# A change to a kernel

A Trainium2 kernel in Tile for eight cores. Each change is traced through the code before it is run; then its result is given, and at the end why.

## The inputs

From the reference program:

~~~python
D_MODEL = 1024
BATCH = 1
SEQ = 512
DEPTH = 2
N_MIXERS = 2
N_HGRN_LAYERS = (DEPTH + 1) // 2
N_ATTN_LAYERS = DEPTH // 2
HGRN_EXPAND = 128
HGRN_HEADS = D_MODEL // HGRN_EXPAND
HGRN_HEAD_K = HGRN_EXPAND
HGRN_HEAD_V = D_MODEL // HGRN_HEADS
HGRN_CHUNK = 32
ATTN_HEAD_DIM = 64
ATTN_HEADS = D_MODEL // (2 * ATTN_HEAD_DIM)
ATTN_BLOCK = 128
ROPE_THETA = 10000.0
MOE_GROUPS = 4
MOE_EXPERTS_PER_GROUP = 8
MOE_EXPERTS = MOE_GROUPS * MOE_EXPERTS_PER_GROUP
MOE_TOP_K = 2
MOE_FF = D_MODEL // 2
MOE_BLOCK = 256
DEEPNORM_ALPHA = (2 * DEPTH) ** 0.25
DEEPNORM_BETA = (8 * DEPTH) ** -0.25
NORM_EPS = 1e-5
kernel_name = "hybrid_hgrn2_diffattn_hmoe_deepnorm"
_drawn_inputs = setup_float32
def setup_float32(seed: int = 0) -> dict:
    key = jax.random.key(0)
    ks = jax.random.split(key, 24)
    D, F, E = D_MODEL, MOE_FF, MOE_EXPERTS
    nrm = lambda k, shape, s: jax.random.normal(k, shape, jnp.float32) * s
    hgrn_w_in = nrm(ks[6], (N_HGRN_LAYERS, D, 4 * D), D ** -0.5)
    hgrn_w_in = hgrn_w_in.at[:, :, 2 * D:3 * D].multiply(DEEPNORM_BETA)
    attn_w_in = nrm(ks[10], (N_ATTN_LAYERS, D, 3 * D), D ** -0.5)
    attn_w_in = attn_w_in.at[:, :, 2 * D:].multiply(DEEPNORM_BETA)
    return {
        "x": nrm(ks[0], (BATCH, SEQ, D), 1.0),
        "c": nrm(ks[1], (BATCH, D), 1.0),
        "ada_w": nrm(ks[2], (DEPTH, D, 6 * D), 0.5 * D ** -0.5),
        "ada_b": nrm(ks[3], (DEPTH, 6 * D), 0.02),
        "ln_g": 1.0 + nrm(ks[4], (DEPTH, 2, D), 0.02),
        "ln_b": nrm(ks[5], (DEPTH, 2, D), 0.02),
        "hgrn_w_in": hgrn_w_in,
        "hgrn_w_out": nrm(ks[7], (N_HGRN_LAYERS, D, D), DEEPNORM_BETA * D ** -0.5),
        "hgrn_lb": nrm(ks[8], (N_HGRN_LAYERS, HGRN_HEADS * HGRN_HEAD_K), 0.5),
        "hgrn_norm_w": 1.0 + nrm(ks[9], (N_HGRN_LAYERS, HGRN_HEAD_V), 0.02),
        "attn_w_in": attn_w_in,
        "attn_w_out": nrm(ks[11], (N_ATTN_LAYERS, D, D), DEEPNORM_BETA * D ** -0.5),
        "attn_lambda": nrm(ks[12], (N_ATTN_LAYERS, 4, ATTN_HEAD_DIM), 0.1),
        "attn_subln_w": 1.0 + nrm(ks[13], (N_ATTN_LAYERS, 2 * ATTN_HEAD_DIM), 0.02),
        "router_g_w": nrm(ks[14], (DEPTH, D, MOE_GROUPS), D ** -0.5),
        "router_g_b": nrm(ks[15], (DEPTH, MOE_GROUPS), 0.01),
        "router_e_w": nrm(ks[16], (DEPTH, D, E), D ** -0.5),
        "router_e_b": nrm(ks[17], (DEPTH, E), 0.01),
        "moe_w1": nrm(ks[18], (DEPTH, E, D, F), D ** -0.5),
        "moe_w3": nrm(ks[19], (DEPTH, E, D, F), D ** -0.5),
        "moe_w2": nrm(ks[20], (DEPTH, E, F, D), DEEPNORM_BETA * F ** -0.5),
    }
def setup_float32(seed=0):
    import zlib
    import numpy as np
    out = dict(_drawn_inputs(seed))
    spreads = {}
    factors = {'ada_b': 4.767,
     'hgrn_norm_w': 146.846,
     'attn_lambda': 8.0,
     'attn_subln_w': 110.116,
     'router_g_b': 198.155,
     'router_e_b': 168.593}
    for name, (base, spread) in spreads.items():
        noise = np.random.default_rng([zlib.crc32(name.encode()), seed]).standard_normal(out[name].shape)
        drawn = base * np.exp(spread * noise) if base else spread * noise
        out[name] = __import__('jax').numpy.asarray(drawn.astype(out[name].dtype))
    for name, factor in factors.items():
        out[name] = (out[name] * factor).astype(out[name].dtype)
    return out
def setup_inputs():
    return {k: jnp.asarray(v).astype(jnp.bfloat16) for k, v in setup_float32(0).items()}
~~~

## The kernel

This version passes the check below. Parts that the changes do not touch are left out, as marked.

~~~python
import math
import numpy as np
import ml_dtypes
from concourse import mybir
import concourse.bass as bass
from concourse.dve_ops import TENSOR_MUL_SAT
from concourse.kernels.custom_comms.mesh import tile_mesh_allgather_device, tile_mesh_alltoall_device
AF = mybir.ActivationFunctionType
ALU = mybir.AluOpType
AX = mybir.AxisListType
BF = mybir.dt.bfloat16
F32 = mybir.dt.float32
I32 = mybir.dt.int32
F16 = mybir.dt.float16
G = [list(range(8))]
# ... lines 16 to 27 left out
def _consts():
    parts, off = [], {}
    pos = 0
    def add(name, a):
# ... lines 32 to 35 left out
        parts.append(a)
    add("ident", np.eye(128))
# ... lines 38 to 59 left out
def kernel(tc, ins, outs):
    E = mybir.EngineType
    order = tc.manual_schedule(engines={E.PE, E.Activation, E.DVE, E.SP, E.Pool})
    order.__enter__()
    _body(tc, ins, outs, order)
def _body(tc, ins, outs, order):
    nc = tc.nc
    V, S_, T, GP = nc.vector, nc.scalar, nc.tensor, nc.gpsimd
    cnp, coff = _consts()
    NC0 = 256
    cdram = nc.inline_tensor(cnp, name="consts")
# ... lines 71 to 73 left out
    with tc.sbuf_pool(name="sb", bufs=1) as sb, tc.sbuf_pool(name="ex", bufs=4) as ex:
        pid = nc.partition_id()
        consts = sb.tile([128, cnp.shape[1]], BF, name="consts_sb")
        def C(name):
            o, n = coff[name]
            return consts[:, o:o + n]
        ident = C("ident")
        ones = C("ones")
        onesf = sb.tile([128, 128], F32, name="onesf")
        GP.memset(onesf[:], 1.0)
        iota1 = sb.tile([128, 512], F16, name="iota1")
        GP.iota(iota1[:], [[1, 512]], base=1, channel_multiplier=0, allow_small_or_imprecise_dtypes=True)
        mod = sb.tile([128, 96], F32, name="mod")
        modK = sb.tile([128, 2, 2, 8], F32, name="modK")
        vA = sb.tile([128, 66], F32, name="vA")
        vK = sb.tile([128, 2, 4, 8], F32, name="vK")
# ... lines 90 to 92 left out
        for i in range(2):
            GP.memset(wrb[i][:, :, 4:8], 0.0)
            GP.memset(rb[i][:, 4:8], -3.0e38)
        slotid = sb.tile([128, 4], F32, name="slotid")
# ... lines 97 to 99 left out
        PT = sb.tile([128, 4, 512], BF, name="PT", tag="PT")
# ... lines 101 to 110 left out
        def bc(v, n=64):
            return v.unsqueeze(2).to_broadcast([128, 8, n])
        ewt = {}
        eslice = bass.ds
        paced, depth = [], [2]
        junk = sb.tile([1, 64], BF, name="junk")
# ... lines 117 to 123 stand in the diff
                nc.sync.dma_start(out=junk[:, j:j + 1], in_=paced[-depth[0]])
            nc.sync.dma_start(out=out, in_=in_)
            paced.append(probe)
        def gate(ap):
            nc.sync.dma_start(out=(junk if ap.dtype == BF else junk32)[0:1, 0:1], in_=ap)
        def bcast_ag(cc, k, out, in_, pat, **kw):
            return cc.remote_dma_broadcast_einops(out, in_, remote_sem=cc.sems[k], repeat=pat, **kw)
        def load_up(i, g):
# ... lines 132 to 136 left out
            for a in range(0, 4, 2):
                e = bass.ds(h4 + (g * 8 + a), 2)
                pdma(w1[:, a:a + 2, :, :].rearrange("p e k f -> p e (k f)"), ins["moe_w1"][i, e, :, :].rearrange("e (p k) f -> p e (k f)", p=128), w1[0:1, a, 0, 0:1])
                pdma(w3[:, a:a + 2, :, :].rearrange("p e k f -> p e (k f)"), ins["moe_w3"][i, e, :, :].rearrange("e (p k) f -> p e (k f)", p=128), w3[0:1, a, 0, 0:1])
        def load_down(i, g):
            h4 = (pid & 1) * 4
            w2 = ewt[i, g][2]
            for a in range(0, 4, 2):
                e = bass.ds(h4 + (g * 8 + a), 2)
                pdma(w2[:, a:a + 2, :], ins["moe_w2"][i, e, :, :].rearrange("e f d -> f e d"), w2[0:1, a, 0:1])
        HV = []
        def half(r, dt):
            if dt == 0:
                HV.append((sb.tile([128, 8, 64], BF, name="rbf", tag="rbf"), sb.tile([128, 8, 64], BF, name="sqb", tag="sqb")))
# ... lines 151 to 155 left out
        def warm(ps, n, tag="warm"):
            wp = ps.tile([128, 256], F32, name="warm", tag=tag)
            for _ in range(n):
                T.matmul(wp[:], ident, consts[:, 0:256], start=True, stop=True)
        with tc.sbuf_pool(name="hpo", bufs=1) as ho:
# ... lines 161 to 164 left out
            with tc.sbuf_pool(name="ip", bufs=1) as ip:
                c_sb = ip.tile([128, 1], BF, name="c_sb")
                nc.sync.dma_start(out=c_sb[:], in_=ins["c"][0, :].rearrange("(p o) -> p o", o=1))
                nc.scalar.dma_start(out=consts[:, 0:NC0], in_=cdram[:, 0:NC0])
                aw = {}
                def load_aw(i, a):
                    aw[i, a] = ho.tile([128, 2048], BF, name="aw", tag="aw", bufs=3)
                    nc.sync.dma_start(out=aw[i, a][:], in_=ins["ada_w"][i, :, a * 2048:(a + 1) * 2048])
                load_aw(0, 0)
                x_sb = ex.tile([128, 4, 1024], BF, name="x_sb", tag="w2")
                for q in range(4):
                    nc.sync.dma_start(out=x_sb[:, q, :], in_=ins["x"][0, q * 128:(q + 1) * 128, :])
                vecB = ip.tile([96, 128], BF, name="vecB")
                nc.sync.dma_start(out=vecB[:], in_=ins["ada_b"][:, :].rearrange("i (t p) -> (i t) p", p=128))
# ... lines 179 to 186 left out
                V.tensor_tensor(cond[:, 1:2], cf[:], cond[:, 0:1], op=ALU.subtract)
                def modpart(mps, lhs, out):
# ... lines 189 to 193 left out
                    S_.copy(hi[:, :n], p[:, :n, 0])
                    V.tensor_tensor(out, hi[:, :n], p[:, :n, 1], op=ALU.add)
                def std(i, a, j0=0, j1=16):
                    return [aw[i, a][:, j * 128:(j + 1) * 128] for j in range(j0, j1)]
                def alt(i, a, off):
                    v = aw[i, a][:, off:off + 1024].rearrange("r (p k) -> r k p", k=8)
                    return [v[:, k, :] for k in range(8)]
# ... lines 201 to 207 stand in the diff
                    nc.sync.dma_start(out=win[:, :, s, :], in_=ins["hgrn_w_in"][0, :, bass.ds(pid * 128 + s * 1024, 128)].rearrange("(k p) f -> p k f", p=128))
                nc.sync.dma_start(out=consts[:, NC0:], in_=cdram[:, NC0:])
                vecA = ip.tile([66, 128], BF, name="vecA")
                nc.sync.dma_start(out=vecA[64:65, :], in_=ins["hgrn_norm_w"][:, :])
                nc.sync.dma_start(out=vecA[65:66, :], in_=ins["attn_subln_w"][:, :])
                nc.sync.dma_start(out=vecA[0:32, :], in_=ins["ln_g"][:, :, :].rearrange("i j (t p) -> (i j t) p", p=128))
                nc.sync.dma_start(out=vecA[32:64, :], in_=ins["ln_b"][:, :, :].rearrange("i j (t p) -> (i j t) p", p=128))
                load_aw(0, 1)
                load_aw(0, 2)
                nc.sync.dma_start(out=slotid[:], in_=sdram[:, :])
                def load_small(i):
                    nc.sync.dma_start(out=vKb[:, i, 0:2, :], in_=ins["ada_b"][i, 3072:5120].rearrange("(c p k) -> p c k", c=2, p=128))
                    nc.sync.dma_start(out=vKb[:, i, 2, :], in_=ins["ln_g"][i, 0, :].rearrange("(p k) -> p k", p=128))
                    nc.sync.dma_start(out=vKb[:, i, 3, :], in_=ins["ln_b"][i, 0, :].rearrange("(p k) -> p k", p=128))
                    nc.sync.dma_start(out=wrb[i][:, :, 0:4], in_=ins["router_g_w"][i, :, :].rearrange("(k p) f -> p k f", p=128))
                    nc.sync.dma_start(out=wrb[i][:, :, 8:40], in_=ins["router_e_w"][i, :, :].rearrange("(k p) f -> p k f", p=128))
                    nc.sync.dma_start(out=rb[i][:, 0:4], in_=ins["router_g_b"][i:i + 1, :].partition_broadcast(64))
                    nc.sync.dma_start(out=rb[i][:, 8:40], in_=ins["router_e_b"][i:i + 1, :].partition_broadcast(64))
# ... lines 226 to 228 left out
                for q in range(4):
                    for h in range(2):
                        p = ps.tile([128, 4, 128], BF, name="xtp", tag=("xtp", "pj")[h], bufs=(2, 3)[h])
                        for a in range(4):
                            dt = h * 4 + a
                            T.transpose(p[:, a, :], x_sb[:, q, dt * 128:(dt + 1) * 128], ident)
                        if h:
                            V.tensor_copy(xT[:, 4:8, q * 128:(q + 1) * 128], p[:])
                        else:
                            S_.copy(xT[:, 0:4, q * 128:(q + 1) * 128], p[:])
                vB = sb.tile([128, 96], F32, name="vB")
                pv2 = ps.tile([128, 96], BF, name="pv2", tag="pv")
                T.transpose(pv2[:], vecB[:], ident[0:96, 0:96])
                V.tensor_copy(vB[:], pv2[:])
                V.tensor_reduce(mod[:, 0:16], mAall[:].rearrange("p r f -> p f r"), axis=AX.X, op=ALU.add)
                V.tensor_tensor(mod[:, 0:16], mod[:, 0:16], vB[:, 0:16], op=ALU.add)
                V.tensor_scalar(mod[:, 8:16], mod[:, 8:16], 1.0, None, op0=ALU.add)
                for dt in range(8):
                    if dt % 3 == 2:
                        S_.activation(hT[:, dt, :], xT[:, dt, :], AF.Identity, bias=mod[:, dt:dt + 1], scale=mod[:, 8 + dt:9 + dt])
# ... lines 249 to 261 left out
                V.tensor_scalar(xoA[:], xT[:, :, bass.ds(pid * 64, 64)], ALPHA, None, op0=ALU.mult)
                qp = proj(0)
                qb = ho.tile([128, 512], BF, name="qb", tag="qb")
                S_.copy(qb[:], qp[:])
# ... lines 266 to 272 left out
                S_.copy(vb[:], vp[:])
# ... lines 274 to 279 left out
                V.tensor_tensor(ad[:], pd[:], ident.unsqueeze(1).to_broadcast([128, 4, 128]), op=ALU.mult)
                pv = ps.tile([128, 66], BF, name="pv", tag="pv")
                T.transpose(pv[:], vecA[:], ident[0:66, 0:66])
                S_.copy(vA[:], pv[:])
# ... lines 284 to 294 left out
                def finish_mod_v(i):
                    if i == 0:
                        V.tensor_reduce(mBs[:, 0:48], mB0all[:].rearrange("p r f -> p f r"), axis=AX.X, op=ALU.add)
                    else:
                        V.tensor_reduce(mBs[:, 48:112], mB1all[:].rearrange("p r f -> p f r"), axis=AX.X, op=ALU.add)
                def finish_mod_p(i):
                    for dst, so, n in (((16, 0, 16), (32, 24, 16)), ((48, 48, 16), (64, 64, 16), (80, 88, 16)))[i]:
                        GP.tensor_tensor(mod[:, dst:dst + n], mBs[:, so:so + n], vB[:, dst:dst + n], op=ALU.add)
                    for o in ((32,), (56, 80))[i]:
                        GP.tensor_scalar(mod[:, o:o + 8], mod[:, o:o + 8], 1.0, None, op0=ALU.add)
                    GP.tensor_copy(vK[:, i], vKb[:, i])
                    for c, so in (((0, 16), (1, 40)), ((0, 80), (1, 104)))[i]:
                        GP.tensor_tensor(modK[:, i, c, :], mBs[:, so:so + 8], vK[:, i, c, :], op=ALU.add)
                    GP.tensor_scalar(modK[:, i, 1, :], modK[:, i, 1, :], 1.0, None, op0=ALU.add)
            Ks, Wp, cs, bb = [], [], [], []
            def combine(a, b, sc, sh, nm):
                A = sb.tile([128, 8], F32, name=nm + "A")
                B = sb.tile([128, 8], F32, name=nm + "B")
                GP.tensor_tensor(A[:], a, sc, op=ALU.mult)
                GP.tensor_tensor(B[:], b, sc, op=ALU.mult)
                GP.tensor_tensor(B[:], B[:], sh, op=ALU.add)
                return A, B
            def combineA(a, b, nm):
                A = sb.tile([128, 8], F32, name=nm + "A")
                B = sb.tile([128, 8], F32, name=nm + "B")
                GP.tensor_scalar(A[:], a, ALPHA, None, op0=ALU.mult)
                GP.tensor_scalar(B[:], b, ALPHA, None, op0=ALU.mult)
# ... lines 322 to 344 stand in the diff
                b_ = sb.tile([64, 40], F32, name="bb%d" % i)
                V.tensor_copy(c_[:], pr_[:, 0, :])
                V.tensor_tensor(b_[:], pr_[:, 1, :], rb[i][:], op=ALU.add)
                cs.append(c_)
                bb.append(b_)
            if True:
# ... lines 351 to 353 left out
                for k in range(0, 4, 2):
                    pdma(wout[0][k // 4][:, k % 4:k % 4 + 2, :], ins["hgrn_w_out"][0, k * 128:(k + 2) * 128, :].rearrange("(k p) f -> p k f", p=128), wout[0][k // 4][0:1, k % 4, 0:1])
                load_aw(1, 1)
                load_aw(1, 2)
                for k in range(4, 8, 2):
                    pdma(wout[0][k // 4][:, k % 4:k % 4 + 2, :], ins["hgrn_w_out"][0, k * 128:(k + 2) * 128, :].rearrange("(k p) f -> p k f", p=128), wout[0][k // 4][0:1, k % 4, 0:1])
                nc.sync.dma_start(out=lp[:], in_=ins["attn_lambda"][0:1, :, :].rearrange("o a b -> o (a b)").partition_broadcast(128))
                if True:
                    for q in range(4):
                        T.matmul(oT[:, q * 128:(q + 1) * 128], vb[:, q, :], ad[:, q, :], start=(q == 0), stop=False, skip_group_check=True)
                    b0 = tc.collective(replica_groups=G, shared_outs=[mB0all[:]], sems=1)
# ... lines 365 to 370 stand in the diff
                        QV = QQ[:].rearrange("p (q n two h) -> p q n two h", q=4, two=2, h=h)
                        KV = KK[:].rearrange("p (q n two h) -> p q n two h", q=4, two=2, h=h)
# ... lines 373 to 378 stand in the diff
                            T.matmul(OV[:, q, :, 1, :], vb[:, q, :], al[:, q, :], start=False, stop=False, skip_group_check=True)
                        FV = F[:].rearrange("p (n two) -> p n two", two=2)
                        nb = 256 // h
                        Q2 = QQ[:].rearrange("p (n two h) -> p n two h", two=2, h=h)[:, :, 1, :]
                        K2 = KK[:].rearrange("p (n two h) -> p n two h", two=2, h=h)[:, :, 0, :]
                        V.tensor_tensor(Q2, Q2, FV[:, :, 0].unsqueeze(2).to_broadcast([128, nb, h]), op=ALU.mult)
                        GP.tensor_tensor(K2, K2, FV[:, :, 1].unsqueeze(2).to_broadcast([128, nb, h]), op=ALU.mult)
# ... lines 386 to 391 left out
                        if li == 3:
                            hi0 = ho.tile([128, 48], F32, name="hi", tag="hi", bufs=2)
                            S_.copy(hi0[:], mp_[:, :, 0])
                            V.tensor_tensor(mB0[:], hi0[:], mp_[:, :, 1], op=ALU.add)
                        if li == 4:
                            bcast_ag(c0, 0, mB0all[:], mB0[:], "R p f -> S p R f")
# ... lines 398 to 401 left out
                    S_.copy(a1[:], p1[:])
# ... lines 403 to 410 left out
                    S_.copy(a2[:], p2[:])
# ... lines 412 to 421 left out
                    for hh in range(2):
                        hs = slice(hh * 256, hh * 256 + 256)
                        S_.activation(sq[:, hs], oT[:, hs], AF.Square)
                        ss = ps.tile([128, 256], F32, name="ss", tag="xtp", bufs=2)
                        T.matmul(ss[:], ones, sq[:, hs], start=True, stop=True)
                        sss.append(ss)
                    mats = std(1, 0) + std(1, 1) + alt(1, 1, 1024) + std(1, 2) + alt(1, 2, 0)
# ... lines 429 to 435 stand in the diff
                        S_.activation(rs[:, hs], rs[:, hs], AF.Exp, scale=-0.5)
                        V.tensor_tensor(gw[:, hs], gw[:, hs], rs[:, hs], op=ALU.mult)
                        V.tensor_tensor(og[:, hs], oT[:, hs], gw[:, hs], op=ALU.mult)
# ... lines 439 to 444 stand in the diff
                def outproj(i, og, wo, xoA, r, nwarm):
                    oall = sb.tile([128, 8, 64], BF, name="oall", tag="oall")
                    so = [oall[:]] + ([mB1all[:]] if i == 0 else [])
                    with tc.collective(replica_groups=G, shared_outs=so, sems=len(so)) as cc:
                        inc = cc.remote_dma_broadcast_einops(oall[:], og[:].rearrange("p (s f) -> p s f", s=8), remote_sem=cc.sems[0], rearrange="R p S f -> S p R f")
                        if i == 0:
                            bcast_ag(cc, 1, mB1all[:], mB1[:], "R p f -> S p R f")
# ... lines 452 to 469 left out
        def ln_rows(ps, r, halves, W=None):
# ... lines 471 to 477 left out
            for k in range(8):
                T.transpose(tr[k // 4][:, k % 4 * 128:k % 4 * 128 + 128], rbf[:, k, :], ident)
            if W is not None:
                st2 = ps.tile([64, 40], F32, name="st2", tag="st2")
                for k in range(8):
                    T.matmul(st2[:, 0:40], r[:, k, :], W[:, k, :], start=(k == 0), stop=(k == 7))
# ... lines 484 to 486 left out
            mu, m2, va, rs, nm = (sm[:, j:j + 1] for j in range(5))
            V.tensor_scalar(mu, st[:, 36:37], 1.0 / 1024, None, op0=ALU.mult)
            V.tensor_tensor(m2, mu, mu, op=ALU.mult)
            V.scalar_tensor_tensor(va, st[:, 37:38], 1.0 / 1024, m2, op0=ALU.mult, op1=ALU.subtract)
# ... lines 491 to 493 left out
            V.scalar_tensor_tensor(nm, mu, -1.0, rs, op0=ALU.mult, op1=ALU.mult)
            return tr, st2, mu, rs, nm
        def norm_rows(tr, mu, rs, nm):
            zr = sb.tile([64, 1024], BF, name="zr", tag="zr")
            S_.activation(zr[:, 0:512], tr[0][:], AF.Identity, bias=nm, scale=rs)
            V.tensor_scalar(zr[:, 512:1024], tr[1][:], mu, rs, op0=ALU.subtract, op1=ALU.mult)
            return zr
# ... lines 501 to 507 stand in the diff
                    tr, lg, mu, rs, nm = ln_rows(ps, r, HV[-1], Wp[i])
                    zr = norm_rows(tr, mu, rs, nm)
                    zinc = bcast_ag(cc, 0, zall[:], zr[:], "R (q p) f -> S (R p) q f", sizes={"q": 4})
                    L = sb.tile([64, 40], F32, name="L", tag="L")
                    t_ = sb.tile([64, 40], F32, name="t_", tag="t_")
                    V.scalar_tensor_tensor(t_[:], cs[i][:], nm, bb[i][:], op0=ALU.mult, op1=ALU.add)
# ... lines 514 to 521 left out
                    V.tensor_scalar(goh[:], iota1[0:64, 0:4], gif[:], None, op0=ALU.is_equal)
                    V.tensor_scalar(wt[:, 12:16], iota1[0:64, 0:4], gif[:], None, op0=ALU.is_gt)
# ... lines 524 to 528 left out
                    S_.activation(ge[:], L[:, 0:4], AF.Exp, bias=gn[:], accum_out=gsum[:])
                    es = sb.tile([64, 4, 8], F32, name="es", tag="es")
                    V.tensor_tensor(es[:], L[:, 8:40].rearrange("p (g c) -> p g c", g=4), goh[:].unsqueeze(2).to_broadcast([64, 4, 8]), op=ALU.mult)
                    el = sb.tile([64, 8], F32, name="el", tag="el")
                    V.tensor_reduce(el[:], es[:].rearrange("p g c -> p c g"), axis=AX.X, op=ALU.add)
# ... lines 534 to 542 left out
                    V.reduce_sum(den[:], pw[:], axis=AX.X)
# ... lines 544 to 546 left out
                    winc = bcast_ag(cc, 1, wall[:], wt[:], "R (q p) f -> S (R p) q f", sizes={"q": 4})
                    if i == 0:
                        finish_mod_v(1)
                    cc.wait_inc(cc.sems[0], zinc, acquire=[zall[:]])
# ... lines 551 to 557 left out
                else:
# ... lines 559 to 562 left out
                    for s in range(3):
                        pdma(awin[:, :, s, :], ins["attn_w_in"][0, :, bass.ds(pid * 128 + s * 1024, 128)].rearrange("(k p) f -> p k f", p=128), awin[0:1, 0, s, 0:1])
# ... lines 565 to 567 left out
                xs = mp.tile([128, 8, 1024], BF, name="xs")
                S_.activation(xs[:, :, 512:1024], ident[:, 0:1].unsqueeze(2).to_broadcast([128, 8, 512]), AF.Identity, scale=0.0)
                ycomp = mp.tile([128, 1024, 8], BF, name="ycomp")
                gTs = mp.tile([128, 1024], BF, name="gTs")
                S_.activation(gTs[:, 512:1024], ident[:, 0:1].to_broadcast([128, 512]), AF.Identity, scale=0.0)
                rank = mp.tile([128, 4], F32, name="rank")
                P = mp.tile([128, 4, 512], BF, name="P", tag="act", bufs=2)
                ci = mp.tile([1, 8], I32, name="ci")
# ... lines 576 to 578 left out
                wm = mp.tile([128, 4, 32, 4], BF, name="wm", tag="t", bufs=2)
                GP.tensor_copy(wm[:], wall[:, :, bass.ds(h4, 4)].unsqueeze(2).to_broadcast([128, 4, 32, 4]))
                regs, offr = {}, {}
                with tc.psum_pool(name="psR", bufs=1) as ps:
                    cum = ps.tile([128, 6, 4], F32, name="cum")
                    for q in range(4):
                        T.matmul(cum[:, 0:4, :], ones, lt[:, q, :].unsqueeze(1).to_broadcast([128, 4, 4]), start=(q == 0), stop=False, skip_group_check=True)
# ... lines 586 to 592 left out
                    key = mp.tile([128, 4, 4], F32, name="key")
                    V.scalar_tensor_tensor(key[:], cum[:, 0:4, :], 1.0, goh, op0=ALU.add, op1=ALU.mult)
                    V.tensor_reduce(rank[:], key[:], axis=AX.X, op=ALU.add)
                    for q in range(4):
                        V.tensor_scalar(P[:, q, :], iota1[:], rank[:, q:q + 1], None, op0=ALU.is_equal)
# ... lines 598 to 600 left out
                def load_regs(nm, e, g, strided):
# ... lines 602 to 604 left out
                    regs[nm, g] = s1
                    if strided:
                        s8 = e.shape_register(4 + g)
                        e.move_shape([s8], [[(8, rg)]])
                        regs[nm + "8", g] = s8
                def load_off(nm, e, g):
                    offr[nm, g] = e.value_load(ci[0:1, 4 + g:5 + g], min_val=0, max_val=512)
# ... lines 612 to 620 stand in the diff
                    V.tensor_copy(gw_[:], gTs[:, bass.ds(offr["V", g], 512)])
                    gws[g] = gw_[:]
                with tc.psum_pool(name="psD", bufs=1) as ps:
# ... lines 624 to 632 stand in the diff
                            V.tensor_scalar(xs[:, k, 0:512], p[:], KA[:, k:k + 1], KB[:, k:k + 1], op0=ALU.mult, op1=ALU.add)
                            load_regs("V", V, k // 2, True)
                            if k > 1:
                                load_off("V", V, k // 2)
                        else:
                            S_.activation(xs[:, k, 0:512], p[:], AF.Identity, bias=KB[:, k:k + 1], scale=KA[:, k:k + 1])
# ... lines 639 to 644 stand in the diff
                    S_.copy(gTs[:, 0:512], gp_[:])
                    window(1)
# ... lines 647 to 655 stand in the diff
                        V.tensor_tensor(xo[:], xsp[:], bc(XA[:]), op=ALU.mult)
                    def up(g, j):
                        w1, w3, _ = ewt[i, g]
                        tr_, vr, ar = regs["T", g], regs["V", g], regs["S", g]
                        if j == 0:
                            acts[g] = mp.tile([128, 4, 512], BF, name="act", tag="act", bufs=2)
                        act, xw, gw_ = acts[g], xws[g], gws[g]
                        h1, h3, gb = bank("h1"), bank("h3"), bank("gb")
                        for h, w in ((h1, w1), (h3, w3)):
                            for k in range(8):
                                T.matmul(h[:].shape_from_register(tr_), w[:, j, k, :], xw[:, k, :].shape_from_register(tr_), start=(k == 0), stop=(k == 7))
                        T.matmul(gb[:].shape_from_register(tr_), ident[:, j:j + 1].to_broadcast([128, 128]), gw_.shape_from_register(tr_), start=True, stop=True)
                        s = mp.tile([128, 512], BF, name="s", tag="s", bufs=2)
                        S_.activation(s[:].shape_from_register(ar), h1[:].shape_from_register(ar), AF.Silu)
# ... lines 670 to 701 stand in the diff
                        mid()
                    for g in range(1, 4):
                        for j in range(4):
                            up(g, j)
                            if g == 3 and j == 3:
                                S_.preload_act_table_set(LNEXP)
                            down(g - 1, (2 * j, 2 * j + 1))
                        if i == 0 and g == 1:
# ... lines 710 to 743 stand in the diff
                        yp = ps.tile([128, 512], F32, name="yp2", tag="yp2", bufs=4)
                        for rr in range(8):
                            T.matmul(yp[:, 0:64], ident, yv[:, rr, dt, :], start=(rr == 0), stop=(rr == 7))
                        V.scalar_tensor_tensor(rout[:, dt, :], yp[:, 0:64], M(i, 5)[:, dt:dt + 1], xo[:, dt, :], op0=ALU.mult, op1=ALU.add)
                        half(rout, dt)
            return rout
        def mid():
            finish_mod_p(1)
            router_prep_p(1)
            H2.append(combine(LNG(0, 1), LNB(0, 1), M(1, 1), M(1, 0), "h2"))
        H2, gb_rows = [], []
        tkf = sb.tile([128, 4], F32, name="tkf")
        tid = sb.tile([128, 4], mybir.dt.uint32, name="tid")
        r = moe(0, r, mid, 20)
        with tc.sbuf_pool(name="ap", bufs=1) as ap:
            wout1 = ap.tile([128, 8, 1024], BF, name="wout1")
            zall2 = ap.tile([128, 4, 1024], BF, name="zall2")
            with tc.collective(replica_groups=G, shared_outs=[zall2[:]], sems=1) as cc, tc.psum_pool(name="psM", bufs=1) as ps:
                tr, _, mu, rs, nm = ln_rows(ps, r, HV[-1])
                router_prep_t(ps, 1)
                zr = norm_rows(tr, mu, rs, nm)
                router_prep_v(1)
                zinc = bcast_ag(cc, 0, zall2[:], zr[:], "R (q p) f -> S (R p) q f", sizes={"q": 4})
# ... lines 767 to 769 left out
            for k in range(0, 8, 2):
                pdma(wout1[:, k:k + 2, :], ins["attn_w_out"][0, k * 128:(k + 2) * 128, :].rearrange("(k p) f -> p k f", p=128), wout1[0:1, k, 0:1])
# ... lines 772 to 777 left out
            V.tensor_reduce(lsum[:], lpm[:], axis=AX.X, op=ALU.add)
# ... lines 779 to 781 left out
            V.tensor_tensor(nlam[:], lexp[:, 1:2], lexp[:, 0:1], op=ALU.subtract)
# ... lines 783 to 788 left out
            with tc.psum_pool(name="psF", bufs=4) as ps:
# ... lines 790 to 795 left out
                for k in range(8):
                    p = sp("ht", BF, [128, 4, 128])
                    for q in range(4):
                        T.transpose(p[:, q, :], zall2[:, q, k * 128:(k + 1) * 128], ident)
# ... lines 800 to 802 left out
                    else:
                        S_.activation(hv, p[:], AF.Identity, bias=HB[:, k:k + 1], scale=HA[:, k:k + 1])
                qkv = ap.tile([128, 4, 384], BF, name="qkv")
                for q in range(4):
# ... lines 807 to 811 left out
                    else:
                        S_.copy(qkv[:, q, :], p[:, 0:384])
                Pm2 = ap.tile([128, 4, 64], BF, name="Pm2")
                V.tensor_copy(Pm2[:], PT[:, :, bass.ds(pid * 64, 64)])
                tbs, rots = [], []
                def unperm(sl):
                    p = ob4("qk")
                    for q in range(4):
                        T.matmul(p[:], qkv[:, q, sl * 128:(sl + 1) * 128], PT[:, q, :], start=(q == 0), stop=(q == 3))
                    tb = ap.tile([128, 512], BF, name="tb", tag="tb", bufs=2)
                    S_.copy(tb[:], p[:])
                    tbs.append(tb)
                def rotm(m):
                    p2 = sp("arot")
                    T.matmul(p2[:], C("rot"), tbs[m][:], start=True, stop=True)
                    rots.append(p2)
                def rope(m):
                    ro = ap.tile([128, 512], BF, name="ro%d" % m)
                    rb_ = ap.tile([128, 512], BF, name="rb_", tag="rb_", bufs=2)
                    V.tensor_tensor(ro[:], tbs[m][:], C("cos"), op=ALU.mult)
                    V.tensor_tensor(rb_[:], rots[m][:], C("sin"), op=ALU.mult)
                    if m == 0:
                        V.tensor_tensor(ro[:], ro[:], rb_[:], op=ALU.add)
                        return ro
                    for a in range(2):
                        hp = slice(64 * a, 64 * a + 64)
                        V.tensor_tensor(krm[a][hp, :], ro[hp, :], rb_[hp, :], op=ALU.add)
# ... lines 839 to 843 left out
                for m in range(2):
                    GP.memset(krm[m][64 - 64 * m:128 - 64 * m, :], 0.0)
                xs = ps.tile([128, 8, 64], F32, name="xs2", tag="o", bufs=4)
                def own2(ks):
                    for k in ks:
                        for q in range(4):
                            T.matmul(xs[:, k, :], zall2[:, q, k * 128:(k + 1) * 128], Pm2[:, q, :], start=(q == 0), stop=(q == 3))
# ... lines 851 to 855 left out
                for t in range(4):
                    for q in range(4):
                        T.matmul(vp[:, t * 128:(t + 1) * 128], PT[:, q, t * 128:(t + 1) * 128], qkv[:, q, 256:384], start=(q == 0), stop=(q == 3))
                vb = ap.tile([128, 4, 128], BF, name="avb", tag="vb")
                S_.copy(vb[:], vp[:].rearrange("p (q f) -> p q f", q=4))
# ... lines 861 to 867 left out
                def smax(q, m, p, o):
                    n = (q + 1) * 128
                    T.matmul(p[:, o:o + n], qr[:, q * 128:q * 128 + 128], krm[m][:, :n], start=True, stop=False, skip_group_check=True)
                    T.matmul(p[:, o + n - 128:o + n], ident, C("neg"), start=False, stop=True, skip_group_check=True)
                def rmax(q, m, p, o):
                    mx = ap.tile([128, 1], BF, name="mx", tag="mx", bufs=8)
                    V.reduce_max(mx[:], p[:, o:o + (q + 1) * 128], axis=AX.X)
                    mxs[q, m] = mx
                pTs = {}
                def sT(j, m, p, o):
                    n = (4 - j) * 128
                    T.matmul(p[:, o:o + n], krm[m][:, j * 128:j * 128 + 128], qr[:, j * 128:512], start=True, stop=False, skip_group_check=True)
                    T.matmul(p[:, o:o + 128], C("neg"), ident, start=False, stop=False, skip_group_check=True)
                    for q in range(3, j - 1, -1):
                        c = o + (q - j) * 128
                        T.matmul(p[:, c:c + 128], mxs[q, m][:, 0:1].to_broadcast([128, 128]), C("nident"), start=False, stop=True, skip_group_check=True)
# ... lines 884 to 888 left out
                def fill(n):
                    for _ in range(n):
                        T.matmul(wps[:, 0:256], ident, consts[:, 0:256], start=True, stop=True)
                oS = {}
                def pv(j):
# ... lines 894 to 914 left out
                V.tensor_tensor(xo2[:], xs[:], bc(X2[0][:]), op=ALU.mult)
# ... lines 916 to 923 left out
                for j in (1, 0):
# ... lines 925 to 929 left out
                    if j == 1:
# ... lines 931 to 933 left out
                        pv(3)
                        pv(2)
                pv(1)
                pv(0)
# ... lines 938 to 962 left out
        with tc.sbuf_pool(name="fp", bufs=1) as fp, tc.psum_pool(name="psG", bufs=1) as ps:
            fall = fp.tile([128, 4, 1024], BF, name="fall")
            cm = tc.collective(replica_groups=G, shared_outs=[fall[:, 0:2, :], fall[:, 2:4, :]], sems=2)
            cc = cm.__enter__()
            tr, _, mu, rs, nm = ln_rows(ps, r, HV[-1])
# ... lines 968 to 971 left out
            S_.activation(za[:], tr[0][:], AF.Identity, bias=nm, scale=rs)
            V.scalar_tensor_tensor(zf[:, 512:1024], tr[1][:], mu, gB[:, 512:1024], op0=ALU.subtract, op1=ALU.mult)
# ... lines 974 to 976 left out
            finc = [bcast_ag(cc, h, fall[:, 2 * h:2 * h + 2, :], zr[32 * h:32 * h + 32, :], "R (q p) f -> S (R p) q f", sizes={"q": 2}) for h in range(2)]
# ... lines 978 to 982 left out
            for q in range(4):
                d = GP.indirect_dma_start(out=outs[0][0, :, :], out_offset=bass.IndirectOffsetOnAxis(ap=tid[:, q:q + 1], axis=0), in_=fall[:, q, :], in_offset=None)
                for e in st:
                    tc.declare_no_dep(d.ins, e, reason="every slot holds another token, so the rows differ")
                st.append(d.ins)
~~~

## The check

Each version is built for the chip and then run in the instruction-level simulator with its race detector on. The run must end, and the outputs must be finite and agree with the reference within bounds. A version can fail by a data race, a semaphore race, a deadlock, NaN or inf, wrong values, a read of memory that it has not written, or a refusal by the build. The simulator fills memory that was never written with NaN and refuses most reads of bytes that still belong to an earlier tile. Tile gives a tile its slot at its first write; tiles of one tag take their slots in the order in which the code first writes them, while other ready work may be reordered; a deadlock over slots is found when the kernel is built.

## Change 1, to the kernel above

~~~diff
--- before.py
+++ after.py
@@ -117,7 +117,6 @@
         junk32 = sb.tile([1, 1], F32, name="junk32")
         epsT = sb.tile([128, 1], F32, name="epsT")
         V.memset(epsT[:], EPS)
-        stage = sb.tile([128, 512, 8], BF, name="stage")
         def pdma(out, in_, probe):
             if len(paced) >= depth[0]:
                 j = len(paced) % 64
@@ -201,7 +200,6 @@
                 warm(ps, 8, "modp")
                 modpart(ps, std(0, 0), mA[:])
                 tile_mesh_allgather_device(tc, mAall[:], mA[:], "R p f -> S p R f", replica_groups=G)
-                GP.memset(stage[:], 0.0)
                 for s in (1, 0, 2, 3):
                     if s == 1:
                         gate(mA[0:1, 0:1])
@@ -322,23 +320,24 @@
                 return A, B
             wfs, prs, Bs = {}, {}, {}
             def router_prep_p(i):
-                KA, KB = combine(vK[:, i, 2, :], vK[:, i, 3, :], modK[:, i, 1, :], modK[:, i, 0, :], "k%d" % i)
                 A, B = combine(LNG(i, 0), LNB(i, 0), M(i, 4), M(i, 3), "s%d" % i)
-                Ks.append((KA, KB))
                 wf = sb.tile([128, 8, 40], F32, name="wf", tag="wf")
                 GP.tensor_copy(wf[:], wrb[i][:])
                 W = sb.tile([128, 8, 40], F32, name="Wp%d" % i)
                 GP.tensor_tensor(W[:], wf[:], A[:].unsqueeze(2).to_broadcast([128, 8, 40]), op=ALU.mult)
                 Wp.append(W)
-                wfs[i], Bs[i] = wf, B
+                GP.tensor_tensor(wf[:], wf[:], B[:].unsqueeze(2).to_broadcast([128, 8, 40]), op=ALU.mult)
+                Ks.append(combine(vK[:, i, 2, :], vK[:, i, 3, :], modK[:, i, 1, :], modK[:, i, 0, :], "k%d" % i))
+                wfs[i] = wf
+            def router_prep_s(i):
+                WS = sb.tile([128, 2, 40], F32, name="WS", tag="WS")
+                V.tensor_reduce(WS[:, 0, :], Wp[i][:].rearrange("p k f -> p f k"), axis=AX.X, op=ALU.add)
+                V.tensor_reduce(WS[:, 1, :], wfs[i][:].rearrange("p k f -> p f k"), axis=AX.X, op=ALU.add)
+                Bs[i] = WS
             def router_prep_t(ps, i):
-                wf, B, W = wfs[i], Bs[i], Wp[i]
                 pr_ = ps.tile([64, 2, 40], F32, name="pr_", tag="pv")
                 prs[i] = pr_
-                for k in range(8):
-                    T.matmul(pr_[:, 1, :], B[:, k:k + 1].to_broadcast([128, 64]), wf[:, k, :], start=(k == 0), stop=(k == 7))
-                for k in range(8):
-                    T.matmul(pr_[:, 0, :], onesf[:, 0:64], W[:, k, :], start=(k == 0), stop=(k == 7))
+                T.matmul(pr_[:], onesf[:, 0:64], Bs[i][:], start=True, stop=True)
             def router_prep_v(i):
                 pr_ = prs[i]
                 c_ = sb.tile([64, 40], F32, name="cs%d" % i)
@@ -365,6 +364,7 @@
                     c0 = b0.__enter__()
                     mats = std(0, 1) + alt(0, 1, 1024) + std(0, 2) + alt(0, 2, 0)
                     mp_ = ps.tile([128, 48, 2], F32, name="modp", tag="modp", bufs=1)
+                    wfill = ps.tile([128, 256], F32, name="wfill", tag="pv")
                     for li, h in enumerate(LEVELS):
                         n = 64 // h
                         pl = ps.tile([128, 4, 64], F32, name="pl", tag="pj", bufs=3)
@@ -373,6 +373,8 @@
                         OV = oT[:].rearrange("p (q n two h) -> p q n two h", q=4, two=2, h=h)
                         for q in range(4):
                             T.matmul(pl[:, q, :], KK[:, q * 128:(q + 1) * 128], QV[:, q, :, 1, :], start=True, stop=True)
+                        for _ in range(3):
+                            T.matmul(wfill[:], ident, consts[:, 0:256], start=True, stop=True)
                         al = ho.tile([128, 4, 64], BF, name="al", tag="al", bufs=3)
                         V.tensor_tensor(al[:], pl[:], C("m%d" % h).unsqueeze(1).to_broadcast([128, 4, 64]), op=ALU.mult)
                         for q in range(4):
@@ -429,7 +431,8 @@
                     mp_ = ps.tile([128, 64, 2], F32, name="modp", tag="modp", bufs=1)
                     for j in range(64):
                         T.matmul(mp_[:, j, :], mats[j], cond[:], start=True, stop=True)
-                    router_prep_t(ps, 0)
+                    for _ in range(11):
+                        T.matmul(wfill[:], ident, consts[:, 0:256], start=True, stop=True)
                     for hh in range(2):
                         hs = slice(hh * 256, hh * 256 + 256)
                         S_.activation(rs[:, hs], sss[hh][:], AF.Ln, bias=epsT[:], scale=1.0 / 128)
@@ -439,6 +442,8 @@
                     hi1 = ho.tile([128, 64], F32, name="hi1")
                     S_.copy(hi1[:], mp_[:, :, 0])
                     V.tensor_tensor(mB1[:], hi1[:], mp_[:, :, 1], op=ALU.add)
+                    router_prep_s(0)
+                    router_prep_t(ps, 0)
                     router_prep_v(0)
                 psA.__exit__(None, None, None)
                 r = sb.tile([128, 8, 64], F32, name="r", tag="r")
@@ -501,7 +506,7 @@
         def moe(i, r, mid, nwarm):
             rout = sb.tile([128, 8, 64], F32, name="rout", tag="r2")
             with tc.sbuf_pool(name="mp", bufs=1) as mp:
-                zall = mp.tile([128, 4, 1024], BF, name="zall", tag="xw", bufs=2)
+                zall = mp.tile([128, 4, 1024], BF, name="zall", tag="xw", bufs=3)
                 wt = sb.tile([64, 16], BF, name="wt", tag="wt")
                 wall = mp.tile([128, 4, 16], BF, name="wall")
                 with tc.collective(replica_groups=G, shared_outs=[zall[:], wall[:]], sems=2) as cc, tc.psum_pool(name="psL", bufs=1) as ps:
@@ -612,9 +617,8 @@
                 xws, gws = {0: xs[:, :, 0:512]}, {0: gTs[:, 0:512]}
                 acts = {}
                 def window(g):
-                    xw = mp.tile([128, 8, 512], BF, name="xw", tag="xw", bufs=2)
-                    e, nm = (GP, "G") if g == 2 else (V, "V")
-                    e.tensor_copy(xw[:], xs[:, :, bass.ds(offr[nm, g], 512)])
+                    xw = mp.tile([128, 8, 512], BF, name="xw", tag="xw", bufs=3)
+                    V.tensor_copy(xw[:], xs[:, :, bass.ds(offr["V", g], 512)])
                     xws[g] = xw[:]
                 def window_g(g):
                     gw_ = mp.tile([128, 512], BF, name="gw_", tag="gw_", bufs=1)
@@ -624,9 +628,10 @@
                     lh = zall[:].rearrange("t q (p k) -> t q k p", k=8)
                     KA, KB = Ks[i]
                     def bank(name):
-                        return ps.tile([128, 512], F32, name=name, tag="bank", bufs=8)
+                        return ps.tile([128, 512], F32, name=name, tag="bank", bufs=4)
+                    dn = [ps.tile([128, 512], F32, name="dn%d" % a) for a in range(4)]
                     for k in range(8):
-                        p = bank("ro")
+                        p = dn[k % 4]
                         for q in range(4):
                             T.matmul(p[:], lh[:, q, k, :], P[:, q, :], start=(q == 0), stop=(q == 3))
                         if k % 2:
@@ -639,6 +644,7 @@
                             load_regs("S", S_, k // 2, True)
                             if k:
                                 load_regs("T", T, k // 2 - 1, False)
+                                load_off("S", S_, k // 2)
                     gp_ = bank("gp_")
                     for q in range(4):
                         T.matmul(gp_[:], wm[:, q].rearrange("p a b -> p (a b)"), P[:, q, :], start=(q == 0), stop=(q == 3))
@@ -647,9 +653,8 @@
                     load_regs("T", T, 3, False)
                     xo = sb.tile([128, 8, 64], F32, name="xo", tag="xoA", bufs=2)
                     XA, XB = X1[i]
-                    load_off("G", GP, 2)
                     def own():
-                        xsp = ps.tile([128, 8, 64], F32, name="xsp", tag="bank", bufs=8)
+                        xsp = ps.tile([128, 8, 64], F32, name="xsp", tag="bank", bufs=4)
                         for k in range(8):
                             for q in range(4):
                                 T.matmul(xsp[:, k, :], zall[:, q, k * 128:(k + 1) * 128], P[:, q, bass.ds(pid * 64, 64)], start=(q == 0), stop=(q == 3))
@@ -670,32 +675,54 @@
                         t = mp.tile([128, 512], BF, name="t", tag="t", bufs=2)
                         V.custom_op(TENSOR_MUL_SAT, out=t[:].shape_from_register(vr), in0=h3[:].shape_from_register(vr), in1=s[:].shape_from_register(vr), s0=BIG, s1=-BIG)
                         V.custom_op(TENSOR_MUL_SAT, out=act[:, j, :].shape_from_register(vr), in0=gb[:].shape_from_register(vr), in1=t[:].shape_from_register(vr), s0=BIG, s1=-BIG)
-                        if g == 2 and j == 1:
+                        if g == 1 and j == 1:
                             window(3)
+                        if g == 1:
+                            back(j)
+                        if i == 0 and g == 3 and j == 0:
+                            router_prep_s(1)
                         if g < 3 and j == 3:
                             window_g(g + 1)
                     def down(g, dts):
                         w2 = ewt[i, g][2]
                         tr_, vr, ar = regs["T", g], regs["V", g], regs["S", g]
                         v8, a8 = regs["V8", g], regs["S8", g]
-                        stg = stage[:] if g < 3 else xs[:].rearrange("p k s -> p (k s)")[:, 0:4096].rearrange("p (s k) -> p s k", k=8)
                         for dt in dts:
-                            p = bank("ro")
+                            p = dn[dt % 4]
                             for j in range(4):
                                 T.matmul(p[:].shape_from_register(tr_), w2[:, j, dt * 128:(dt + 1) * 128], acts[g][:, j, :].shape_from_register(tr_), start=(j == 0), stop=(j == 3))
-                            if dt % 2:
-                                V.tensor_copy(stg[:, :, dt].shape_from_register(v8), p[:].shape_from_register(vr))
+                            e, nm = (V, "V") if dt % 2 else (S_, "S")
+                            if g == 0:
+                                o_, i_ = ycomp[:, 0:512, dt].shape_from_register(v8 if dt % 2 else a8), p[:].shape_from_register(vr if dt % 2 else ar)
                             else:
-                                S_.activation(stg[:, :, dt].shape_from_register(a8), p[:].shape_from_register(ar), AF.Identity)
-                        if dts[-1] < 7:
+                                o_, i_ = ycomp[:, bass.ds(offr[nm, g], 512), dt], p[:]
+                            d = e.tensor_copy(o_, i_) if dt % 2 else e.activation(o_, i_, AF.Identity)
+                            for x in evs[1 - dt % 2]:
+                                tc.declare_no_dep(d.ins, x, reason="the two engines write other columns")
+                            evs[dt % 2].append(d.ins)
+                    evs = [[], []]
+                    rh = mp.tile([128, 2, 4], BF, name="rh")
+                    rr_ = sb.tile([128, 512], F32, name="rr_", tag="r")
+                    V.tensor_copy(rh[:, 0, :], rank[:])
+                    V.tensor_tensor(rh[:, 1, :], rank[:], rh[:, 0, :], op=ALU.subtract)
+                    def ranks():
+                        rp_ = bank("rp_")
+                        rv = rp_[:].rearrange("m (r q j) -> m r q j", r=8, q=4)
+                        for q in range(4):
+                            for a in range(2):
+                                T.matmul(rv[:, :, q, :], rh[:, a, q:q + 1].to_broadcast([128, 128]), ident, start=(a == 0), stop=(a == 1))
+                        S_.copy(rr_[:], rp_[:])
+                    def back(q):
+                        if i == 0:
+                            V.tensor_scalar(PT[:, q, :], rr_[:], slotid[:, q:q + 1], None, op0=ALU.is_equal)
                             return
-                        if g == 0:
-                            GP.tensor_copy(ycomp[:, 0:512, :], stg)
-                        elif g != 2:
-                            V.tensor_copy(ycomp[:, bass.ds(offr["V", g], 512), :], stg)
+                        V.scalar_tensor_tensor(PT[:, q, :], rr_[:], slotid[:, q:q + 1], iota1[:], op0=ALU.is_equal, op1=ALU.mult, accum_out=tkf[:, q:q + 1])
+                        if q == 3:
+                            V.tensor_scalar(tid[:], tkf[:], -1.0, None, op0=ALU.add)
                     for j in range(4):
                         up(0, j)
                     own()
+                    ranks()
                     window(2)
                     GP.tensor_tensor(xo[:], xo[:], bc(XB[:]), op=ALU.add)
                     if mid is not None:
@@ -710,34 +737,15 @@
                             load_up(1, 0)
                             load_down(1, 0)
                             depth[0] = 2
-                    V.tensor_copy(ycomp[:, bass.ds(offr["V", 2], 512), :], stage[:])
                     down(3, range(8))
                     if i == 1:
                         for a, (nm, tg, nb) in enumerate((("gB", "xoA", 2), ("bB", "r", 1))):
                             t = sb.tile([64, 1024], BF, name=nm, tag=tg, bufs=nb)
                             nc.sync.dma_start(out=t[:], in_=ins[("ln_g", "ln_b")[a]][1, 1:2, :].partition_broadcast(64))
                             gb_rows.append(t)
-                yrecv = mp.tile([128, 8, 512], BF, name="yrecv", tag="xw", bufs=2)
+                yrecv = mp.tile([128, 8, 512], BF, name="yrecv", tag="xw", bufs=3)
                 tile_mesh_alltoall_device(tc, yrecv[:], ycomp[:].rearrange("p s k -> p (s k)")[:, 0:4096].rearrange("p (s f) -> p s f", s=8), replica_groups=G)
                 with tc.psum_pool(name="psE", bufs=1) as ps:
-                    rh = mp.tile([128, 2, 4], BF, name="rh")
-                    V.tensor_copy(rh[:, 0, :], rank[:])
-                    V.tensor_tensor(rh[:, 1, :], rank[:], rh[:, 0, :], op=ALU.subtract)
-                    rp_ = ps.tile([128, 512], F32, name="rp_")
-                    rv = rp_[:].rearrange("m (r q j) -> m r q j", r=8, q=4)
-                    for q in range(4):
-                        for a in range(2):
-                            T.matmul(rv[:, :, q, :], rh[:, a, q:q + 1].to_broadcast([128, 128]), ident, start=(a == 0), stop=(a == 1))
-                    rr_ = mp.tile([128, 512], F32, name="rr_", tag="act", bufs=2)
-                    S_.copy(rr_[:], rp_[:])
-                    for q in range(4):
-                        if i == 0:
-                            V.tensor_scalar(PT[:, q, :], rr_[:], slotid[:, q:q + 1], None, op0=ALU.is_equal)
-                        else:
-                            eq = mp.tile([128, 512], F32, name="eq", tag="act", bufs=2)
-                            V.scalar_tensor_tensor(eq[:], rr_[:], slotid[:, q:q + 1], iota1[:], op0=ALU.is_equal, op1=ALU.mult, accum_out=tkf[:, q:q + 1])
-                    if i == 1:
-                        V.tensor_scalar(tid[:], tkf[:], -1.0, None, op0=ALU.add)
                     warm(ps, 16 if i == 0 else 14)
                     yv = yrecv[:].rearrange("p r (f k) -> p r k f", k=8)
                     for dt in range(8):
~~~

### Trace

1. Hunks in order.
 - `stage` [128,512,8] BF (8192 bytes a partition) and its memset go.
 - `router_prep_p` is reordered, and `wf` is multiplied in place by `B`. A new `router_prep_s` fills `WS` [128,2,40] F32, and `router_prep_t` becomes one matmul.
 - `wfill`, PSUM tag "pv", takes 3 dummy matmuls a level and 11 later. `router_prep_t(ps, 0)` moves behind the `mB1` add.
 - Tag "xw" goes from 2 to 3 slots, and `window` is always on V.
 - psD: "bank" goes from 8 to 4, plus `dn[0..3]`. `load_off("S", ...)` is added and "G" removed.
 - `down` writes `ycomp` directly, with `declare_no_dep`.
 - `rh`, `rr_`, `ranks` and `back` move into psD. `rr_` takes tag "r" of `sb`, and the dummy output becomes `PT`.

2. Router algebra. Formerly row 1 was the sum over k and p of B[p,k]·wf[p,k,f], and row 0 the sum of W. Now GP makes `W` from `wf`, then overwrites `wf` with `wf*B`. V reduces over k into WS[:,0] and WS[:,1], and `onesf[:, 0:64]` sums over partitions. Output [64,2,40] matches rhs [128,2,40], 80 fp32 columns in one bank, with the same index order as `router_prep_v` reads. Does the in-place product harm `W`? `W` is made from `wf` earlier on GP, and Tile makes the overwrite of `wf` wait for that read. The sums agree.

3. Who writes WS before `router_prep_t`? For i=0, `router_prep_s(0)` stands one line above. For i=1, `router_prep_s(1)` is in `up` at g=3, j=0; `mid()` called `router_prep_p(1)` before the g loop, and `router_prep_t(ps, 1)` follows in psM. The second WS reuses the slot after the i=0 matmul, long past. `Ks[i]` is still appended once per call.

4. Tag "pv": pv2, pv, wfill, pr_. The first wfill matmul waits for `S_.copy(vA[:], pv[:])`, earlier in code. pr_ is first written after the last of the 11 wfill matmuls, on the same engine. Could another "pv" tile start in between? The printed lines show none; lines 386 to 421 are partly left out, and this cannot be settled there. wfill is written by TensorE only, so no other engine shares its bank during that span.

5. Tag "xw", three slots: zall 0, xw1 slot 1, xw2 slot 2, xw3 slot 0, yrecv slot 1. xw3 is written at g=1, j=1 on V. zall's last readers are the `lh` matmuls and `own()`, both issued before the g=1 loop. yrecv waits for xw1's readers, up(1,0..3). Every wait points backward in code, so manual order has no cycle.

6. PSUM in psD: 4 + 4 = 8 banks, exactly full. Ring: gp_ 0; up(0,0) h1 1, h3 2, gb 3; up(0,1) h1 0, h3 1, gb 2; and so on through xsp and rp_. Each reused bank waits for a reader issued earlier: Silu, a TENSOR_MUL_SAT, the `gTs` copy for gp_ or the multiply into `xo` for xsp; rp_ is read at once by S. The `ro` tiles use dn[k%4], with V reading odd k and S even k. In `down`, dn[dt%4] keeps the same parity, so a bank has one reading engine. No cycle shows.

7. Offsets. V loads at k=3,5,7, giving g=1,2,3. S loads at k=2,4,6, giving g=1,2,3. `window(2)` now needs ("V",2), loaded at k=5. No remaining line reads "G". With max 512, `ds(off,512)` ends at 1024, the size of `ycomp`.

8. Full reads of `p[:]` for g≥1. The matmul writes only n_g columns. The rest holds an earlier product or `ro`, which wrote all 512 columns of all four banks, so the bytes are finite and written. Does a cleared has_written bit spoil the read? The Trainium skill's PSUM page says `first_mm` clears bits, not data, and the old data stays readable by VectorE and ScalarE. Nor do the bits gate the read here: `pl` issues four start=True matmuls into one bank, then reads all of it.

9. Is the garbage overwritten? Take counts 100,150,130,132 (offsets 100,250,380). g=0 writes 0..99 by register; g=1 writes 100..611 with 100..249 good; g=2 writes 250..761; g=3 writes 380..891 with 380..511 good. The all-to-all reads slots 0..511, all good and written. This rests on the offsets being running sums, as in the former `ycomp[:, bass.ds(offr["V", g], 512), :]` copies. The group order must hold per column: column dt is always written by one engine, and Tile's waits between that engine's own overlapping writes stay.

10. `declare_no_dep` covers pairs of opposite parity only. They write different dt columns, hence different 2-byte elements, at every offset; they read different dn banks. No true dependence is cut: d still depends on its own matmuls, and the next matmul on d. The all-to-all depends on the writers themselves, which the call does not touch. How the builder keeps older writers on overlap is not shown.

11. `rr_` in tag "r". In moe(0), `r` has that slot; its last printed reader is `ln_rows`, before psD. `ranks` writes after. moe(1) is the same; `bB` follows `rr_` in tag "r", created after down(3), while back(3) read `rr_` at g=1. Sizes are 512·4 = 2048, 8·64·4 = 2048 and 1024·2 = 2048 bytes. `rout` is "r2". No live tile is lost.

12. `back(q)` with q=j=0..3 at g=1 follows `ranks()`. For i=0 it fills PT before attention reads it. For i=1 PT is a dummy; attention's reads are past and nothing later reads PT, so only `tkf` matters. Its bf16 output cannot hold 511, but does the accumulator see rounding? The Vector page gives FP32 compute, and the Vector state page calls the accumulator a separate hardware resource. `tkf` is F32, so sums up to 512 stay exact on that account. The Trainium skill does not say outright that the sum precedes the cast; this stays a small doubt. `tid` comes after q=3, when all four columns exist.

13. Tag "act": P, act0, act1, act2, act3 with two slots. act1 needs P freed by `own()`, issued earlier; `ranks` reads `rh` and `ident`, not P. act2 needs down(0): in g=2, up(2,0) comes after down(0,(6,7)). Holds.

14. Space while mp is open: −8192 for stage, +8192 for the third xw slot, +320 for WS; `rh` was already in mp. The total cannot be formed from the printed lines. Operands: GP touches SBUF only; ScalarE and VectorE write `ycomp` in SBUF, so the narrow PSUM-write rule is not met.

15. Weighing: no certain fault was found. The riskiest new access is the full-width write `ycomp[:, bass.ds(offr[nm, g], 512), dt]`; it is closed by `e, nm = (V, "V") if dt % 2 else (S_, "S")`, which keeps each column on one engine, whose overlapping writes Tile still orders. Remaining doubts are the accumulator beside a bf16 output (wrong values), the unseen "pv" uses (deadlock) and 320 bytes of space. The forecast is a pass.

Verdict before the run: it passes the check (chance of passing: 80 in 100).

### Result

The version passed the check.

## Why change 1 passed

A near version read memory that it had not written, or went out of bounds:

~~~text
concourse.bass_interp.WorkerFailure: Worker process crashed during simulation: 1 (exit code 1), 2 (exit code 1), 3 (exit code 1), 4 (exit code 1), 5 (exit code 1), 6 (exit code 1), 7 (exit code 1), 8 (exit code 1)
Worker 1 raised RuntimeError: Attempt to read data for psum tensor ro_1801 (id: 96) accessed memory that's potentially conflicting with
- rp__1561 (line 631, id: 72)
(The other workers' errors are in this exception's `raised`, and on stderr.)
~~~

From that version to this one:

~~~diff
--- before.py
+++ after.py
@@ -629,7 +629,8 @@
                     KA, KB = Ks[i]
                     def bank(name):
-                        return ps.tile([128, 512], F32, name=name, tag="bank", bufs=8)
+                        return ps.tile([128, 512], F32, name=name, tag="bank", bufs=4)
+                    dn = [ps.tile([128, 512], F32, name="dn%d" % a) for a in range(4)]
                     for k in range(8):
-                        p = bank("ro")
+                        p = dn[k % 4]
                         for q in range(4):
                             T.matmul(p[:], lh[:, q, k, :], P[:, q, :], start=(q == 0), stop=(q == 3))
@@ -654,5 +655,5 @@
                     XA, XB = X1[i]
                     def own():
-                        xsp = ps.tile([128, 8, 64], F32, name="xsp", tag="bank", bufs=8)
+                        xsp = ps.tile([128, 8, 64], F32, name="xsp", tag="bank", bufs=4)
                         for k in range(8):
                             for q in range(4):
@@ -688,5 +689,5 @@
                         v8, a8 = regs["V8", g], regs["S8", g]
                         for dt in dts:
-                            p = bank("ro")
+                            p = dn[dt % 4]
                             for j in range(4):
                                 T.matmul(p[:].shape_from_register(tr_), w2[:, j, dt * 128:(dt + 1) * 128], acts[g][:, j, :].shape_from_register(tr_), start=(j == 0), stop=(j == 3))
~~~

The easiest place to break is the full-width read in `down`. For g≥1 the code reads all of `p[:]`, while the matmul writes only `p[:].shape_from_register(tr_)`, so the columns past the group's count must already belong to this tile.

The line that keeps it right is `dn = [ps.tile([128, 512], F32, name="dn%d" % a) for a in range(4)]`. Each `dn` is one tile for the whole pool. Its first writers, the `lh` matmuls through `p = dn[k % 4]`, fill all 512 columns, and `p = dn[dt % 4]` keeps using that same tile. The tail therefore holds finite values of its own, and the part of it inside slots 0 to 511 is overwritten by the later groups' columns.

In the near version `p = bank("ro")` made a new tile for each dt in a ring shared with `rp_`. The message names exactly this: a read of `ro_1801` touches bytes that still belong to `rp__1561`, whose matmuls wrote the full bank. That is the `p[:]` read at g≥1, since the `ro` tiles of the `lh` loop come before `rp_` and g = 0 reads through a register shape. The rule is the checker's, seen in the message: most reads, through a later tile, of bytes that still belong to an earlier tile are refused.

On a chip. No chip run of this version is shown, and a pass in the simulator leaves that open.

The trace in hindsight. The forecast was right. Step 8 decided it, with step 6: `ro` wrote all 512 columns of all four `dn` banks, so the tail is the tile's own. Step 9 closes the values by group order.

Step 14 counts "−8192 for stage, +8192 for the third xw slot, +320 for WS". `rr_` also leaves tag "act" for "r"; both hold larger or equal tiles (4096 and 2048 bytes), so the printed growth is still 320 bytes.

The pass settles, in the simulator, the `tkf` accumulator doubt of step 12, the unseen "pv" uses of step 4 and the space. Steps 4 and 10 rested partly on left-out lines or unseen builder behaviour.

To carry over. When an instruction reads a whole PSUM tile after a matmul that wrote only a register-sized part, check that the same tile, not merely the same bank, was fully written earlier, and that a later write replaces the surplus before use.
